# A change to a kernel

A Trainium2 kernel in raw Bass. Each change is traced through the code before it is run; then its result is given, and at the end why.

## The inputs

From the reference program:

~~~python
D_MODEL = 2048
BATCH = 1
SEQ = 512
DEPTH = 1
DEC_BATCH = 8
DEC_SEQ = 8
PAST_LEN = 4096
PAGE_SIZE = 128
HEAD_DIM = 128
N_Q_HEADS = 8
N_KV_HEADS = 2
ATTN_W = N_Q_HEADS * HEAD_DIM
KV_W = N_KV_HEADS * HEAD_DIM
LRU_W = D_MODEL // 2
N_LRU_BLOCKS = 8
LRU_BLOCK = LRU_W // N_LRU_BLOCKS
CONV_W = 4
LRU_C = 8.0
MIX_W = ATTN_W + LRU_W
IN_W = ATTN_W + 2 * KV_W + 2 * LRU_W
D_FF = 4 * D_MODEL
WINDOW = 128
ATTN_BLOCK = WINDOW
N_BUCKETS = 32
MAX_DISTANCE = 128
N_META = 16
EPS = 1e-6
kernel_name = "hymba_griffin_swa_sink_hybrid_step"
_drawn_inputs = setup_inputs
def setup_inputs(seed: int = 0) -> dict:
    key = jax.random.key(seed)
    ks = jax.random.split(key, 32)
    f32 = jnp.float32
    def nrm(k, shape, scale):
        return jax.random.normal(k, shape, f32) * scale
    kv_buf = min(WINDOW, PAST_LEN)
    u = jax.random.uniform(ks[15], (DEPTH, LRU_W), f32, 0.9, 0.999)
    a0 = u ** (1.0 / LRU_C)
    lru_lambda = jnp.log(a0) - jnp.log1p(-a0)
    return {
        "x_prompt": nrm(ks[0], (BATCH, SEQ, D_MODEL), 1.0),
        "x_sample": nrm(ks[1], (DEC_BATCH, DEC_SEQ, D_MODEL), 1.0),
        "cache_k_win": nrm(ks[2], (DEPTH, DEC_BATCH, kv_buf, N_KV_HEADS, HEAD_DIM), 1.0),
        "cache_v_win": nrm(ks[3], (DEPTH, DEC_BATCH, kv_buf, N_KV_HEADS, HEAD_DIM), 1.0),
        "state_conv": nrm(ks[4], (DEPTH, DEC_BATCH, CONV_W - 1, LRU_W), 1.0),
        "state_lru": nrm(ks[5], (DEPTH, DEC_BATCH, LRU_W), 0.5),
        "meta_tokens": nrm(ks[6], (N_META, D_MODEL), 1.0),
        "norm_mix_g": 1.0 + nrm(ks[7], (DEPTH, D_MODEL), 0.02),
        "w_in": nrm(ks[8], (DEPTH, D_MODEL, IN_W), D_MODEL ** -0.5),
        "conv_w": nrm(ks[9], (DEPTH, CONV_W, LRU_W), CONV_W ** -0.5),
        "conv_b": nrm(ks[10], (DEPTH, LRU_W), 0.01),
        "w_gate_a": nrm(ks[11], (DEPTH, N_LRU_BLOCKS, LRU_BLOCK, LRU_BLOCK), LRU_BLOCK ** -0.5),
        "b_gate_a": nrm(ks[12], (DEPTH, LRU_W), 0.01),
        "w_gate_x": nrm(ks[13], (DEPTH, N_LRU_BLOCKS, LRU_BLOCK, LRU_BLOCK), LRU_BLOCK ** -0.5),
        "b_gate_x": nrm(ks[14], (DEPTH, LRU_W), 0.01),
        "lru_lambda": lru_lambda,
        "attn_sinks": nrm(ks[16], (DEPTH, N_Q_HEADS), 1.0),
        "rel_bias": nrm(ks[17], (N_BUCKETS, N_Q_HEADS), 0.5),
        "attn_out_g": 1.0 + nrm(ks[18], (DEPTH, ATTN_W), 0.02),
        "rec_out_g": 1.0 + nrm(ks[19], (DEPTH, LRU_W), 0.02),
        "w_out": nrm(ks[20], (DEPTH, MIX_W, D_MODEL), MIX_W ** -0.5),
        "norm_mlp_g": 1.0 + nrm(ks[21], (DEPTH, D_MODEL), 0.02),
        "w_up": nrm(ks[22], (DEPTH, D_MODEL, D_FF), D_MODEL ** -0.5),
        "w_down": nrm(ks[23], (DEPTH, D_FF, D_MODEL), D_FF ** -0.5),
        "final_norm_g": 1.0 + nrm(ks[24], (D_MODEL,), 0.02),
    }
def setup_inputs(seed=0):
    import zlib
    import numpy as np
    out = dict(_drawn_inputs(seed))
    spreads = {}
    factors = {'b_gate_a': 24.069,
     'b_gate_x': 8.0,
     'attn_sinks': 8.0,
     'attn_out_g': 72.186,
     'rec_out_g': 68.452,
     'norm_mlp_g': 13.315,
     'final_norm_g': 22.616}
    for name, (base, spread) in spreads.items():
        noise = np.random.default_rng([zlib.crc32(name.encode()), seed]).standard_normal(out[name].shape)
        drawn = base * np.exp(spread * noise) if base else spread * noise
        out[name] = __import__('jax').numpy.asarray(drawn.astype(out[name].dtype))
    for name, factor in factors.items():
        out[name] = (out[name] * factor).astype(out[name].dtype)
    return out
~~~

## The kernel

This version passes the check below. Parts that the changes do not touch are left out, as marked.

~~~python
from contextlib import ExitStack
import numpy as np
import concourse.bass as bass
from concourse import mybir
F32 = mybir.dt.float32
F32R = mybir.dt.float32r
ALU = mybir.AluOpType
ACT = mybir.ActivationFunctionType
AX = mybir.AxisListType
P = 128
D_MODEL = 2048
SEQ = 512
# ... lines 13 to 28 left out
T = TP + TS
# ... lines 30 to 32 left out
KT = D_MODEL // P
# ... lines 34 to 45 left out
SLABS_IN = SLABS_REC + SLABS_QKV
SLABS_OUT = KT * 2
S_OUT = SLABS_IN
SLABS = SLABS_IN + SLABS_OUT
G_OUT = 2 * NB + HEADS + 2 * KV
NORM_X, NORM_ALL = (0, T), (META, TA)
# ... lines 52 to 70 left out
UP = D_FF // (2 * P)
DEPTH = KT // 2
DOWN = UP + DEPTH - 1
TILES2 = UP + DOWN
QSLOTS = DEPTH + 1
HW = HA
CW = 4 * HW
def window(v):
    if v < UP:
        return list(range(DEPTH))
    t = v - UP
    return list(range(max(0, t - DEPTH + 1), min(t + 1, UP)))
UP_SLOT = [8, 0, 1, 5, 2, 3, 4, 6]
EARLY = 4
TURN = 4
HEAD = 4
def quad_at(v, j):
    return UP_SLOT[j] if v < UP else (DEPTH - 1 + j) % QSLOTS
def quad_number(v, j):
    return j if v < UP else DEPTH + j
SUMMED = range(1, DEPTH + 1)
def diffs_before(n):
    return 3 * (n - sum(DEPTH + j < n for j in SUMMED))
FIN_BANKS = [(3, 1), (7, 5)]
# ... lines 95 to 98 left out
for _v in range(TILES2):
    W_AT.append(W_AT[-1] + 4 * P * P * len(window(_v)))
EVACS = [7 if _v < UP or _v >= 2 * UP - 1 else 6 for _v in range(TILES2)]
EV = [sum(EVACS[:_v]) for _v in range(TILES2 + 1)]
HOMES = 11
HOME = []
# ... lines 105 to 112 left out
def stores_before(v):
    return sum(HOME[w] == HOME[v] for w in range(min(v, 2 * UP - 1)))
# ... lines 115 to 135 left out
def hymba_layer(nc, weights, x_t, params, consts, rel_bias, onehot, gy_mask, w_gates, cache_kt, cache_v,
# ... lines 137 to 139 left out
    hid_dram = nc.dram_tensor("hid_dram", [UP, P, CW], F32, kind="Internal").ap()
    hid_s = nc.dram_tensor("hid_s", [len(SUMMED), P, CW], F32, kind="Internal").ap()
# ... lines 142 to 185 left out
    part = sb("part", [4, HW], F32, sums_at)
# ... lines 187 to 198 left out
    def home(v):
        b = HOME[v]
        if b < 2:
            return stage[:, b, :, :]
        if b < 5:
            return ramp[:, b - 2, :, :]
        return fin[:, b - 5, :, :] if b < 8 else fin_b[:, b - 8, :, :]
# ... lines 206 to 213 left out
    acc = small("acc", [T])
# ... lines 215 to 255 left out
    ps = ctx.enter_context(nc.psum_tensor("ps", [P, 8, BANK], F32))
# ... lines 257 to 270 left out
    slab_used = sem("slab_used")
# ... lines 272 to 322 left out
    h_stored = sem("h_stored")
# ... lines 324 to 327 left out
    prod_done = sem("prod_done")
    evac = sem("evac")
    s1_ready = sem("s1_ready")
    p4_ready = sem("p4_ready")
# ... lines 332 to 334 left out
    home_stored = [sem(f"home_stored{i}") for i in range(2 + 3)]
    base_landed = [sem(f"base_landed{i}") for i in range(HOMES)]
    rec_head = sem("rec_head")
    u_ready = sem("u_ready")
    hid_landed = sem("hid_landed")
    quad_hi = sem("quad_hi")
    quad_lo = sem("quad_lo")
    diff_ready = sem("diff_ready")
    s_summed = sem("s_summed")
    s_stored = sem("s_stored")
    s_landed = [sem(f"s_landed{i}") for i in range(2)]
    diff_hi = sem("diff_hi")
# ... lines 347 to 365 left out
    def live(buf, k=None):
# ... lines 367 to 388 left out
    def quad_src(n):
        return quad_in[:, (n % 2 if n < DEPTH else 1), :, :]
    def quad_slot(n):
        return UP_SLOT[n] if n < DEPTH else (n - 1) % QSLOTS
    def diff_buf(n):
        if n - DEPTH in (2, 4, 6):
            return diff_b[:, :, :]
        return late[:, n % 2, 0:4, :] if EARLY <= n < DEPTH else diff[:, :, :]
    def quad_formed(v):
        if v == UP - 12:
            return DEPTH
# ... lines 400 to 405 stand in the diff
        return None if v == UP else quad_formed(v)
    def blk_wait(eng, v, b):
        eng.wait_ge(blk_landed[(4 * v + b) % 6], 16 * ((4 * v + b) // 6 + 1))
    block = ctx.enter_context(nc.Block())
    @block.sync
    def _(sp):
        def raw_load(i, slot, wait):
            if wait:
                sp.wait_ge(hi_ready, i * RAW + (slot - 1))
                sp.wait_ge(lo_ready, i * RAW + (slot - 1))
            sp.dma_start(w_raw[:, slot, :], weights_v[i, slot]).then_inc(raw_landed[slot], 16)
# ... lines 417 to 439 left out
        def w_load(v, b):
            if v >= TILES2:
                return
            g = 4 * v + b
            if g >= 6:
                vo, bo = divmod(g - 6, 4)
                sp.wait_ge(wl_ready, 7 * vo + W_FREED[bo])
            elif g == 3:
                sp.wait_ge(hi_ready, SLABS)
                sp.wait_ge(lo_ready, SLABS)
            elif g == 5:
                sp.wait_ge(slab_used, SLABS)
            n = P * P * len(window(v))
            at = W_AT[v] + b * n
            sp.dma_start(w_block(v, b), w_mlp[at:at + n].rearrange("(p n) -> p n", p=P)).then_inc(blk_landed[g % 6], 16)
        def home_flat(v):
            return home(v).rearrange("p b n -> p (b n)")
        def store_hid(v):
            sp.wait_ge(hid_squared, v + 1)
            sp.dma_start(hid_dram[v], home_flat(v)).then_inc(home_stored[HOME[v]], 16)
        def store_sum(v):
            sp.wait_ge(evac, EV[v + 1])
            sp.dma_start(h_dram[(v - UP) % DEPTH], home_flat(v)).then_inc(home_stored[HOME[v]], 16)
        def base_load(v):
            t = v - UP
            if t < DEPTH:
                sp.wait_ge(h_stored, 48 * DEPTH)
            else:
                sp.wait_ge(home_stored[HOME[v - DEPTH]], 16 * (stores_before(v - DEPTH) + 1))
# ... lines 469 to 474 stand in the diff
            if j == 0:
                sp.wait_ge(diff_lo, DEPTH)
            if j - 1 not in SUMMED:
                sp.wait_ge(diff_ready, diffs_before(n))
            sp.wait_ge(home_stored[HOME[j]], 16 * (stores_before(j) + 1))
            if j not in SUMMED:
                sp.dma_start(quad_src(n).rearrange("p b n -> p (b n)"), hid_dram[j]).then_inc(hid_landed, 16)
                return
            sp.dma_start(quad_src(n)[:, 0:3, :].rearrange("p b n -> p (b n)"), hid_dram[j, :, 0:3 * HW]).then_inc(hid_landed, 16)
            if j != 2:
                sp.wait_ge(diff_lo, n if j in (1, 8) else n - 1)
            k = SUMMED.index(j)
            sp.wait_ge(s_stored, 16 * (k + 1))
            sp.dma_start(diff_buf(n).rearrange("p b n -> p (b n)"), hid_s[k]).then_inc(s_landed[j % 2], 16)
        for b in range(4):
            w_load(0, b)
        w_load(1, 0)
        w_load(1, 1)
        for v in range(TILES2):
# ... lines 494 to 500 stand in the diff
                    base_load(2 * UP + t)
            if v == 2 * UP:
                sp.wait_ge(prod_done, 7 * v)
                for t in (4, 5, 6):
                    base_load(2 * UP + t)
            if UP < v <= 2 * UP - 1:
# ... lines 507 to 519 stand in the diff
                hid_load(0)
            if v == UP - 8:
                hid_load(1)
            if UP < v < 2 * UP - 2:
                hid_load(v - UP + 2)
            w_load(v + 2, 0)
            w_load(v + 2, 1)
            if v - 1 in SUMMED:
                k = SUMMED.index(v - 1)
                sp.wait_ge(s_summed, 3 * k + 3)
                sp.dma_start(hid_s[k], diff[:, :, :].rearrange("p b n -> p (b n)")).then_inc(s_stored, 16)
        def y_store(half, f):
            b = 2 * half
            sp.dma_start(y_t[(f - 1) % DEPTH, :, b:b + 2, :], home(2 * UP - 1 + f)[:, b:b + 2, :]).then_inc(stored, 16)
# ... lines 534 to 540 left out
        sp.wait_ge(h_stored, 48 * DEPTH)
        for b in range(2 + 3):
            sp.wait_ge(home_stored[b], 16 * sum(HOME[w] == b for w in range(2 * UP - 1)))
        sp.wait_ge(stored, 16 * (2 + 16 + 3))
    @block.tensor
    def _(pe):
        def products(slot, k, buf, kk, first, last, meta=False):
            c0, width = (0, HALF) if meta else (META, HA)
            wh, wl = w_hi[slot][:, k, :], w_lo[slot][:, k, :]
            for part, (w, lo) in enumerate(((wh, 0), (wh, 1), (wl, 0))):
                for half in range(2):
                    ins = nc.tensor.matmul(ps[:, 2 * buf + half, 0:width], w,
                                           act_tile(lo, kk)[:, c0 + half * width:c0 + (half + 1) * width],
                                           start=first and part == 0, stop=last and part == 2)
            return ins
        def slab(s, slot, buf, k0, first, last, ready=None, meta=False, head=None):
            pe.wait_ge(hi_ready, s + 1)
            pe.wait_ge(lo_ready, s + 1)
            for k in range(SLAB_K):
                if ready is not None:
                    ready(k)
                ins = products(slot, k, buf, k0 + k, first and k == 0, last and k == SLAB_K - 1, meta)
                if k == head:
                    ins.then_inc(rec_head, 1)
            ins.then_inc(slab_used, 1)
        def group(g, s, slot, buf, meta=False):
            pe.wait_ge(group_out, g - 1)
            slab(s, slot, buf, 0, True, False, meta=meta)
            slab(s + 1, slot + 1, buf, 8, False, True, meta=meta)
        def token_sums(*parts, cols=NORM_ALL, bank=7):
            for t, c in enumerate(norm_blocks(cols)[0]):
                for j, part in enumerate(parts):
                    ins = nc.tensor.matmul(ps[:, bank, BANK - 8 + t:BANK - 7 + t], part[:, c:c + P], ones[:, 0:1],
                                           start=j == 0, stop=j == len(parts) - 1)
            ins.then_inc(sums_ready, 1)
        def spread(n, width=TA, bank=5):
            pe.wait_ge(diag_ready, n + 1)
            for i, c in enumerate(range(0, width, BANK)):
                w = min(BANK, width - c)
                ins = nc.tensor.matmul(ps[:, bank + i, 0:w], ones, diag[:, c:c + w], start=True, stop=True)
            ins.then_inc(spread_ready, 1)
        def spread_half(src, bank):
            nc.tensor.matmul(ps[:, bank, 0:HW], ones, src, start=True, stop=True).then_inc(spread_ready, 1)
# ... lines 584 to 614 left out
        slab(4, 0, 0, 0, True, False, meta=True)
# ... lines 616 to 618 left out
        slab(5, 1, 0, 8, False, True, meta=True)
# ... lines 620 to 655 left out
        def scores(u):
# ... lines 657 to 660 left out
            if kind == "prompt":
                k0, nk, _ = keys_of(i)
# ... lines 663 to 742 left out
        with pe.Fori(1, KT // 2 - TURN // 2) as j:
            for b in range(4):
# ... lines 745 to 748 left out
                slab(j * 4 + S_OUT + b, b, b % 2, 8 - 8 * (b % 2), True, True)
        for i in range(SLABS_OUT - 2 * TURN, SLABS_OUT):
            m = i - (SLABS_OUT - 2 * TURN) + KT - TURN
            if m == KT - TURN:
                pe.wait_ge(h_half, m)
            elif m < KT + 2:
                pe.wait_ge(group_out, G_OUT + m - 1)
            else:
                pe.wait_ge(h_ready, m - 5)
            slab(S_OUT + i, i % RING, i % 2, 0 if i < SLABS_OUT - TURN else 8, True, True,
                 head=HEAD if i == SLABS_OUT - 1 else None)
        def bank_free(v, i):
            if v == 0:
                if i < 4:
                    pe.wait_ge(h_ready, KT - 1 + i // 2)
            elif v >= UP and i in SEEDED:
                pe.wait_ge(seeded, 4 * (v - UP) + SEEDED.index(i) + 1)
            elif i == 0:
                pe.wait_ge(s1_ready, v)
            elif i == 2:
                pe.wait_ge(p4_ready, v)
            else:
                at = {1: 1, 3: 2, 4: 4, 5: 5, 6: 7}[i]
                pe.wait_ge(evac, EV[v - 1] + at)
        def product(v, i, quads, opens, closes):
            wh, wl = w_half(v, i, 0), w_half(v, i, 1)
            sow = not (v >= UP and i in SEEDED)
            for j in quads:
                k, slot = j - window(v)[0], quad_at(v, j)
# ... lines 778 to 781 left out
            if closes:
                ins.then_inc(prod_done, 1)
# ... lines 784 to 808 left out
        def unit(v):
# ... lines 810 to 814 left out
            for i in range(7):
                bank_free(v, i)
                pe.wait_ge(wl_ready, 7 * v + i + 1)
                if i == 0:
                    pe.wait_ge(quad_lo, newest + 1)
                if i == 3:
                    pe.wait_ge(diff_lo, newest + 1)
                product(v, i, quads, True, True)
# ... lines 823 to 829 stand in the diff
            unit(v)
        def column_sums(src, half, opens=False):
# ... lines 832 to 852 left out
    def _(act):
        def w_high(s, slot, free=True):
            act.wait_ge(raw_landed[slot % RAW], s * 8 + (16 - 8 * (slot % RAW)))
            if free:
                act.wait_ge(slab_used, s - (RING - 1))
            nc.scalar.activation(w_hi[slot][:, :, :], w_raw[:, slot % RAW, :].rearrange("p (k n) -> p k n", k=SLAB_K),
                                 ACT.Copy).then_inc(hi_ready, 1)
        def root(n, blocks=5, at=nrm):
            act.wait_ge(var_ready, n + 1)
            nc.scalar.activation(at[:, 0, 0:blocks], at[:, 1, 0:blocks], ACT.Sqrt).then_inc(root_ready, 1)
# ... lines 863 to 1047 left out
        def square_h(m, slot):
            act.wait_ge(h_ready, m + 1)
            if isinstance(m, int) and m < 2:
                nc.scalar.activation(sq[:, m, META:T], h_tile(m), ACT.Square).then_inc(h_squared, 1)
            else:
                act.wait_ge(h_added, m - 1)
                nc.scalar.activation(sq[:, slot, META:T], h_tile(m), ACT.Square).then_inc(h_squared, 1)
        def store_h(j):
            act.wait_ge(e21_ready, j + 1)
            at = h_dram[j] if isinstance(j, int) else h_dram[bass.ds(j, 1)].rearrange("o p c -> (o p) c")
            act.dma_start(at[:, 0:HW], h_f[:, bass.ds(j * 2 * TA, HW)]).then_inc(h_stored, 16)
            act.dma_start(at[:, HW:3 * HW], h_f[:, bass.ds(j * 2 * TA + TA, TA)]).then_inc(h_stored, 16)
            act.dma_start(at[:, 3 * HW:CW], part[:, 3, :]).then_inc(h_stored, 16)
# ... lines 1061 to 1068 left out
        def gain_late(n):
            if n == 4:
                act.wait_ge(quad_lo, 4)
                act.wait_ge(diff_ready, 3 * 4)
            elif n == 6:
                act.wait_ge(h_half, KT)
            else:
                act.wait_ge(diff_lo, n - 1)
            act.wait_ge(h_ready, 2 * n + 2)
            dst = (home(0)[:, 0:4:3, :], home(0)[:, 1:3, :]) if n == 6 else (late[:, n % 2, 2:6:3, :], late[:, n % 2, 3:5, :])
            nc.scalar.activation(dst[0], halves(h_tile(2 * n)), ACT.Copy, scale=col("g_mlp", 2 * n)).then_inc(u_ready, 1)
            nc.scalar.activation(dst[1], halves(h_tile(2 * n + 1)), ACT.Copy, scale=col("g_mlp", 2 * n + 1)).then_inc(u_ready, 1)
        def quad_high(n):
            if n < EARLY:
                act.wait_ge(u_ready, 2 * n + 2)
                if n in (1, 2):
                    act.wait_ge(slab_used, SLABS - TURN)
                if n == 3:
                    act.wait_ge(h_stored, 48 * 6)
                    act.wait_ge(e21_ready, 4)
            elif n < DEPTH:
                if n == 4:
                    act.wait_ge(rec_head, 1)
                    act.wait_ge(group_out, G_OUT + KT)
                else:
                    act.wait_ge(slab_used, SLABS)
                if n == DEPTH - 1:
                    act.wait_ge(h_stored, 48 * (DEPTH - 1))
                    act.wait_ge(u_ready, 2 * n)
                    act.wait_ge(quad_lo, n)
                    act.wait_ge(h_ready, KT)
            else:
# ... lines 1101 to 1106 stand in the diff
                nc.scalar.activation(quad[:, quad_slot(n), 0, 0, :], h_tile(2 * n)[:, 0:HW], ACT.Copy,
                                     scale=col("g_mlp", 2 * n))
                nc.scalar.activation(quad[:, quad_slot(n), 0, 1:3, :], halves(h_tile(2 * n + 1)), ACT.Copy,
                                     scale=col("g_mlp", 2 * n + 1)).then_inc(quad_hi, 1)
                return
            nc.scalar.activation(quad[:, quad_slot(n), 0, 0:3, :], quad_src(n)[:, 0:3, :], ACT.Copy).then_inc(quad_hi, 1)
        def diff_high(n):
            if n - DEPTH in SUMMED:
                act.wait_ge(s_landed[n % 2], 16 * ((n - DEPTH + 1) // 2))
            else:
                act.wait_ge(diff_ready, diffs_before(n + 1))
            nc.scalar.activation(quad[:, quad_slot(n), 0, 3:7, :], diff_buf(n), ACT.Copy).then_inc(diff_hi, 1)
        def w_round(v, i):
            if v >= TILES2:
                return
            o = 7 * v + i
            if o >= 3:
                act.wait_ge(prod_done, o - 2)
            else:
                act.wait_ge(slab_used, SLABS - 3 + [0, 1, 3][i])
            if i in (0, 1, 6):
                blk_wait(act, v, {0: 0, 1: 3, 6: 2}[i])
            else:
                act.wait_ge(w_summed, 4 * v + {4: 1, 3: 2, 2: 3, 5: 4}[i])
            nc.scalar.activation(w_half(v, i, 0), w_operand(v, i), ACT.Copy).then_inc(wh_ready, 1)
        def seed(v, i):
            k = SEEDED.index(i)
            if k == 0:
                act.wait_ge(base_landed[HOME[v]], 16 * loads_upto(v))
            if i == 2:
                act.wait_ge(p4_ready, v)
            else:
                act.wait_ge(evac, EV[v - 1] + {1: 1, 5: 5, 6: EVACS[v - 1]}[i])
            nc.scalar.activation(ps[:, i, 0:HW], home(v)[:, {1: 0, 2: 3, 5: 2, 6: 1}[i], :], ACT.Copy,
                                 scale=1.0 if i in (1, 2) else -1.0).then_inc(seeded, 1)
# ... lines 1142 to 1179 stand in the diff
            w_round(v + 1, 1)
# ... lines 1181 to 1186 stand in the diff
        for b in range(3):
            w_high(S_OUT + 4 + b, b)
        square_h(0, 0)
        w_high(S_OUT + 7, 3)
        square_h(1, 1)
        store_h(0)
        gain_h(0)
        quad_high(0)
        diff_high(0)
        with act.Fori(1, KT // 2 - TURN // 2) as j:
            for b in range(2):
                w_high(j * 4 + S_OUT + 4 + 2 * b, 2 * b)
                w_high(j * 4 + S_OUT + 5 + 2 * b, 2 * b + 1)
                square_h(j * 2 + b, b)
            store_h(j)
        gain_h(1)
# ... lines 1203 to 1239 stand in the diff
            if f == 0:
                act.wait_ge(diff_lo, DEPTH + UP)
                nc.scalar.activation(fin_acc[:, :, :], home(v), ACT.Square).then_inc(fin_squared, 1)
            else:
                if f > 1:
                    act.wait_ge(fin_added, f - 1)
                nc.scalar.activation(fin_sq[:, :, :], home(v), ACT.Square).then_inc(fin_squared, 1)
        def gain_fin(f):
            v = 2 * UP - 1 + f
            act.wait_ge(fin_squared, f + 1)
            p = (f - 1) % DEPTH
            nc.scalar.activation(home(v)[:, 0:4:3, :], home(v)[:, 0:4:3, :], ACT.Copy, scale=col("g_fin", 2 * p))\
# ... lines 1252 to 1258 stand in the diff
        v = TILES2 - 1
        for b, at in ((0, 1), (2, 5), (3, 6), (1, 7)):
            act.wait_ge(evac, EV[v] + at)
            nc.scalar.activation(fin_last[:, b, :], home(v)[:, b, :], ACT.Square).then_inc(fin_squared, 1)
        root(4, 6, nrm_b)
# ... lines 1264 to 1268 left out
    def _(pool):
        step = Steps(pool, pool_step)
        def w_low(s, slot, free=True):
            pool.wait_ge(raw_landed[slot % RAW], s * 8 + (16 - 8 * (slot % RAW)))
            pool.wait_ge(hi_ready, s + 1)
            if free:
                pool.wait_ge(slab_used, s - (RING - 1))
            nc.gpsimd.tensor_tensor(w_lo[slot][:, :, :], w_raw[:, slot % RAW, :].rearrange("p (k n) -> p k n", k=SLAB_K),
                                    w_hi[slot][:, :, :].bitcast(F32), ALU.subtract).then_inc(lo_ready, 1)
# ... lines 1278 to 1306 left out
        def add_rec(n, first):
            pool.wait_ge(rec_squared, n + 1)
            if first:
                pool.wait_ge(sums_ready, 1)
                nc.gpsimd.tensor_copy(acc[:, META:T], sq[:, 0, META:T]).then_inc(rec_added, 1)
            else:
                pool.wait_ge(rec_added, n)
                nc.gpsimd.tensor_tensor(acc[:, META:T], acc[:, META:T], sq[:, 0, META:T], ALU.add).then_inc(rec_added, 1)
# ... lines 1315 to 1392 left out
    def _(dve):
        step = Steps(dve, dve_step)
        v = nc.vector
        def diagonals(n, features, cols=NORM_ALL, bank=7, at=nrm, dst=diag):
# ... lines 1397 to 1399 left out
            root, var, r, a = (at[:, i, 0:nb] for i in range(4))
# ... lines 1401 to 1415 left out
        def spread_out(n, dst, cols=NORM_ALL, bank=5):
# ... lines 1417 to 1423 left out
        def rsqrt(n, features, dst, cols=NORM_ALL):
# ... lines 1425 to 1549 left out
        def front(u):
# ... lines 1551 to 1559 left out
            if kind == "prompt":
# ... lines 1561 to 1563 left out
                dst = probs[u % 3][:, :, 0:nk]
            else:
                s_in, bias, sink = ps[:, b0, 0:nk], bias_s[:, i, g, :], col("sink_s", g)
                dst = probs[u % 3][:, 0, 0:nk]
# ... lines 1568 to 1603 left out
        def add_half(i, buf, m, done):
            dve.wait_ge(slab_used, i + (S_OUT + 1))
            v.tensor_tensor(live(half_out), acc_pair(buf), live(rn_att), ALU.mult).then_inc(group_out, 1)
            dve.wait_ge(group_out, m + (G_OUT + 1))
            v.tensor_tensor(h_tile(m), h_tile(m), half_out[:, META:T], ALU.add).then_inc(done, 1)
        def base_sum(j):
            if not isinstance(j, int) or j > 0:
                dve.wait_ge(h_stored, j * 48)
            dve.wait_ge(h_ready, j * 2 + 2)
            v.tensor_tensor(part[:, 3, :], h_f[:, bass.ds(j * 2 * TA + HW, HW)], h_f[:, bass.ds(j * 2 * TA + TA + HW, HW)],
                            ALU.add).then_inc(e21_ready, 1)
        def quad_wait(n):
            if n < DEPTH:
                dve.wait_ge(u_ready, 2 * n + 2)
            else:
                dve.wait_ge(hid_landed, 16 * (n - DEPTH + 1))
        def quad_diff(n):
            quad_wait(n)
            if n >= 1:
                dve.wait_ge(diff_lo, n - 1 if EARLY <= n < DEPTH else n)
            d = diff_buf(n)
            if EARLY <= n < DEPTH and n != 6:
                u = late[:, n % 2]
                a11, a12, a1122, a21 = u[:, 2, :], u[:, 3, :], u[:, 2:5:2, :], u[:, 5:6, :]
            else:
                u = home(0) if n == 6 else quad_src(n)
                a11, a12, a1122, a21 = u[:, 0, :], u[:, 1, :], u[:, 0:3:2, :], u[:, 3:4, :]
            v.tensor_tensor(d[:, 0:2, :], a1122, a21.to_broadcast([P, 2, HW]), ALU.subtract).then_inc(diff_ready, 1)
            dve.wait_ge(diff_ready, diffs_before(n) + 1)
            v.scalar_tensor_tensor(d[:, 2, :], d[:, 1, :], -1.0, a11, ALU.mult, ALU.subtract).then_inc(diff_ready, 1)
            dve.wait_ge(diff_ready, diffs_before(n) + 2)
            v.scalar_tensor_tensor(d[:, 3, :], a12, -1.0, d[:, 2, :], ALU.mult, ALU.subtract).then_inc(diff_ready, 1)
        def quad_low(n):
            dve.wait_ge(quad_hi, n + 1)
            if EARLY <= n < DEPTH:
                hi, lo = (quad[:, quad_slot(n), i] for i in range(2))
                v.scalar_tensor_tensor(lo[:, 0, :], h_tile(2 * n)[:, 0:HW], col("g_mlp", 2 * n), hi[:, 0, :].bitcast(F32),
                                       ALU.mult, ALU.subtract)
                v.scalar_tensor_tensor(lo[:, 1:3, :], halves(h_tile(2 * n + 1)), col("g_mlp", 2 * n + 1),
                                       hi[:, 1:3, :].bitcast(F32), ALU.mult, ALU.subtract).then_inc(quad_lo, 1)
                return
            v.tensor_tensor(quad[:, quad_slot(n), 1, 0:3, :], quad_src(n)[:, 0:3, :], quad[:, quad_slot(n), 0, 0:3, :].bitcast(F32), ALU.subtract)\
                .then_inc(quad_lo, 1)
        def diff_low(n):
            dve.wait_ge(diff_hi, n + 1)
            v.tensor_tensor(quad[:, quad_slot(n), 1, 3:7, :], diff_buf(n),
                            quad[:, quad_slot(n), 0, 3:7, :].bitcast(F32), ALU.subtract).then_inc(diff_lo, 1)
        def w_rest(u, i):
            if u >= TILES2:
                return
            dve.wait_ge(wh_ready, 7 * u + i + 1)
            v.tensor_tensor(w_half(u, i, 1), w_operand(u, i), w_half(u, i, 0).bitcast(F32), ALU.subtract).then_inc(wl_ready, 1)
        def w_sum(u, k):
            if u >= TILES2:
                return
            dst, a, b, waits = [(w_block(u, 0), w_block(u, 0), w_block(u, 1), 1),
                                (w_t2[:, 0:len(window(u)) * P], w_block(u, 0), w_block(u, 2), 2),
                                (w_block(u, 3), w_t2[:, 0:len(window(u)) * P], w_block(u, 3), None),
                                (w_block(u, 1), w_block(u, 1), w_block(u, 2), None)][k]
            if waits is not None:
                blk_wait(dve, u, waits)
            if u == 0 and k == 1:
                dve.wait_ge(slab_used, SLABS - 2)
            if k in (0, 2):
                dve.wait_ge(wl_ready, 7 * u + 1 + k // 2)
            if k in (1, 2):
                dve.wait_ge(w_summed, 4 * u + k)
            v.tensor_tensor(dst, a, b, ALU.add).then_inc(w_summed, 1)
        def hid_sums(j):
            k = SUMMED.index(j)
            dve.wait_ge(hid_squared, j + 1)
            if k:
                dve.wait_ge(s_stored, 16 * k)
            else:
                dve.wait_ge(diff_lo, DEPTH)
            c = home(j)
            v.tensor_tensor(diff[:, 0:2, :], c[:, 0:3:2, :], c[:, 3:4, :].to_broadcast([P, 2, HW]), ALU.subtract)\
                .then_inc(s_summed, 1)
            dve.wait_ge(s_summed, 3 * k + 1)
            v.scalar_tensor_tensor(diff[:, 2, :], diff[:, 1, :], -1.0, c[:, 0, :], ALU.mult, ALU.subtract).then_inc(s_summed, 1)
            dve.wait_ge(s_summed, 3 * k + 2)
            v.scalar_tensor_tensor(diff[:, 3, :], c[:, 1, :], -1.0, diff[:, 2, :], ALU.mult, ALU.subtract).then_inc(s_summed, 1)
        def relu(u):
            dve.wait_ge(evac, EV[u + 1])
            c = home(u)
            for h in range(2):
                ch, r = c[:, 2 * h:2 * h + 2, :], rb[:, META + h * HW:META + (h + 1) * HW]
                ins = v.scalar_tensor_tensor(ch, ch, 0.0, r.rearrange("p (o n) -> p o n", o=1).to_broadcast([P, 2, HW]),
                                             ALU.max, ALU.mult)
            ins.then_inc(relu_ready, 1)
# ... lines 1694 to 1761 stand in the diff
        def fin_add(f):
            dve.wait_ge(fin_squared, f + 1)
            if f > 1:
                dve.wait_ge(fin_added, f - 1)
            v.tensor_tensor(fin_acc[:, :, :], fin_acc[:, :, :], fin_sq[:, :, :], ALU.add).then_inc(fin_added, 1)
        def fin_fold():
            dve.wait_ge(fin_added, 6)
            v.tensor_tensor(fin_sum[:, :, :], fin_acc[:, 0:4:2, :], fin_acc[:, 1:4:2, :], ALU.add).then_inc(fin_summed, 1)
# ... lines 1770 to 1795 left out
        first = SLABS_OUT - 2 * TURN
        def add_att(m):
            i = first + m - (KT - TURN)
            dve.wait_ge(h_half, m)
            add_half(i, i % 2, m, h_half)
        def add_rec(m):
            i = first + TURN + m - (KT - TURN)
            dve.wait_ge(h_half, KT)
            dve.wait_ge(h_ready, m)
            add_scaled(i, i % 2, h_tile(m), h_ready)
        def add_square(m):
            dve.wait_ge(h_squared, m + 1)
            dve.wait_ge(h_added, m)
# ... lines 1809 to 1855 stand in the diff
        dve.wait_ge(sums_ready, 5)
        v.tensor_scalar(var, ps[:, 7, BANK - 8:BANK - 2], 1.0 / D_MODEL, EPS, ALU.mult, ALU.add).then_inc(var_ready, 1)
        dve.wait_ge(var_ready, 5)
        dve.wait_ge(root_ready, 5)
        step(v.reciprocal(r, root))
        step(v.scalar_tensor_tensor(a, var, -0.5, r, ALU.mult, ALU.mult))
        step(v.tensor_tensor(a, a, r, ALU.mult))
        step(v.scalar_tensor_tensor(r, a, 1.5, r, ALU.add, ALU.mult))
# ... lines 1864 to 1870 left out
        for half in (1, 0):
            bank = FIN_BANKS[half][0]
# ... lines 1873 to 1992 left out
~~~

## The check

Each version is built for the chip and then run in the instruction-level simulator with its race detector on. The run must end, and the outputs must be finite and agree with the reference within bounds. A version can fail by a data race, a semaphore race, a deadlock, NaN or inf, wrong values, a read of memory that it has not written, or a refusal by the build. The simulator fills memory that was never written with NaN and refuses most reads of bytes that still belong to an earlier tile.

## Change 1, to the kernel above

~~~diff
--- before.py
+++ after.py
@@ -400,6 +400,12 @@
         if UP <= v < 2 * UP - 1:
             return DEPTH + v - UP + 1
         return None
+    def upper_formed(v):
+        if v == UP - 12:
+            return DEPTH
+        if UP + 2 <= v < 2 * UP - 1:
+            return DEPTH + v - UP + 1
+        return None
     def diff_formed(v):
         if v == UP - 1:
             return DEPTH + 1
@@ -469,6 +475,15 @@
             if HOME[v] < 2:
                 sp.wait_ge(home_stored[HOME[v]], 16 * stores_before(v))
             sp.dma_start(home_flat(v), h_dram[t % DEPTH]).then_inc(base_landed[HOME[v]], 16)
+        def upper_load(j):
+            n = DEPTH + j
+            sp.wait_ge(quad_lo, n)
+            sp.wait_ge(home_stored[HOME[j]], 16 * (stores_before(j) + 1))
+            sp.dma_start(quad_src(n)[:, 0:3, :].rearrange("p b n -> p (b n)"), hid_dram[j, :, 0:3 * HW]).then_inc(hid_landed, 16)
+        def sums_load(j):
+            k = SUMMED.index(j)
+            sp.wait_ge(s_stored, 16 * (k + 1))
+            sp.dma_start(diff_buf(DEPTH + j).rearrange("p b n -> p (b n)"), hid_s[k]).then_inc(s_landed[j % 2], 16)
         def hid_load(j):
             n = DEPTH + j
             sp.wait_ge(quad_lo, n)
@@ -494,7 +509,7 @@
             if v == UP:
                 sp.wait_ge(prod_done, 7 * UP)
                 base_load(UP + 1)
-                hid_load(2)
+                sums_load(2)
             if v == 2 * UP - 1:
                 sp.wait_ge(prod_done, 7 * v)
                 for t in (1, 2, 3):
@@ -507,13 +522,18 @@
                 store_sum(v - 1)
             if v <= UP:
                 w_load(v + 1, 2)
+                if v == UP:
+                    w_load(v + 1, 3)
                 if v >= 1:
                     store_hid(v - 1)
             if UP - 1 <= v < 2 * UP and HOME[v + 1] < 2:
                 base_load(v + 1)
             if v > UP:
                 w_load(v + 1, 2)
-            w_load(v + 1, 3)
+            if v != UP:
+                w_load(v + 1, 3)
+            if v == UP - 1:
+                upper_load(2)
             if v in (UP, UP + 1):
                 base_load(v + 2)
             if v == UP - 14:
@@ -823,7 +843,7 @@
                 if v == 1 and i == 0:
                     pe.wait_ge(diag_ready, 4)
                     spread_half(acc[:, 0:HW], 7)
-                if v == 1 and i == 1:
+                if v == 1 and i == 2:
                     pe.wait_ge(rb_ready, 4)
                     spread_half(acc[:, HW:TA], 7)
         for v in range(TILES2):
@@ -1101,6 +1121,8 @@
                 act.wait_ge(hid_landed, 16 * (n - DEPTH + 1))
                 if n == DEPTH:
                     act.wait_ge(rb_ready, 5)
+                elif n <= DEPTH + 2:
+                    act.wait_ge(prod_done, 7 * (UP - 1) + 3)
                 else:
                     act.wait_ge(prod_done, 7 * (UP if n <= 2 * DEPTH else UP + n - DEPTH - 1))
             if EARLY <= n < DEPTH:
@@ -1142,38 +1164,40 @@
         def square_hid(u):
             act.wait_ge(relu_ready, u + 1)
             nc.scalar.activation(home(u), home(u), ACT.Square).then_inc(hid_squared, 1)
-        def unit(v):
-            n = quad_formed(v)
-            more = UP <= v + 1 < TILES2
+        def first_product(v):
             act.wait_ge(prod_done, 7 * v + 1)
             if v >= 1:
                 act.wait_ge(evac, EV[v - 1] + 2)
             nc.scalar.activation(part[:, 0, :], ps[:, 0, 0:HW], ACT.Copy).then_inc(s1_ready, 1)
-            if v >= 1:
-                w_round(v, 3)
-                w_round(v, 4)
-            if 2 <= v <= UP:
-                square_hid(v - 1)
-            if n is not None:
-                quad_high(n)
-            if v == TILES2 - 1:
-                fin_square(6)
-            if v >= 1:
-                w_round(v, 5)
+        def fourth_product(v):
             act.wait_ge(prod_done, 7 * v + 3)
             if v >= 1:
                 act.wait_ge(evac, EV[v - 1] + 4)
             nc.scalar.activation(part[:, 1, :], ps[:, 2, 0:HW], ACT.Copy).then_inc(p4_ready, 1)
+        def unit(v):
+            n = quad_formed(v)
+            more = UP <= v + 1 < TILES2
+            first_product(v)
+            w_round(v, 3)
+            w_round(v, 4)
+            if 2 <= v <= UP:
+                square_hid(v - 1)
+            if upper_formed(v) is not None:
+                quad_high(n)
+            if v == TILES2 - 1:
+                fin_square(6)
+            w_round(v, 5)
+            fourth_product(v)
             w_round(v, 6)
             if v == 1:
                 square_hid(0)
             if n is not None:
                 diff_high(n)
+            if v == UP - 1:
+                quad_high(DEPTH + 1)
             if 2 * UP <= v < TILES2 - 1:
                 fin_square(v - 2 * UP)
             w_round(v + 1, 0)
-            if v == 0:
-                root(3)
             if more:
                 seed(v + 1, 1)
                 seed(v + 1, 2)
@@ -1181,6 +1205,8 @@
             if more:
                 seed(v + 1, 5)
                 seed(v + 1, 6)
+            if v == UP - 1:
+                quad_high(DEPTH + 2)
             w_round(v + 1, 2)
             if 2 * UP <= v < 2 * UP + 4:
                 gain_fin(v - 2 * UP)
@@ -1203,37 +1229,44 @@
         gain_h(2)
         for i in range(SLABS_OUT - TURN, SLABS_OUT):
             w_high(S_OUT + i, i % RING)
+        diff_high(1)
         quad_high(1)
-        diff_high(1)
         quad_high(2)
+        diff_high(2)
         gain_h(3)
+        w_round(0, 0)
+        quad_high(3)
         square_h(KT - 4, 0)
-        diff_high(2)
-        quad_high(3)
-        w_round(0, 0)
+        w_round(0, 1)
         diff_high(3)
-        square_h(KT - 3, 1)
-        store_h(KT // 2 - 2)
         gain_late(4)
-        w_round(0, 1)
-        square_h(KT - 2, 0)
         gain_late(5)
+        diff_high(4)
+        store_h(6)
+        quad_high(4)
         gain_late(6)
-        quad_high(4)
         w_round(0, 2)
         quad_high(5)
+        diff_high(5)
         quad_high(6)
+        square_h(KT - 3, 1)
+        quad_high(7)
+        gain_late(7)
+        w_round(0, 3)
+        w_round(0, 4)
+        w_round(0, 5)
+        first_product(0)
+        fourth_product(0)
+        diff_high(6)
+        square_h(KT - 2, 0)
+        diff_high(7)
         square_h(KT - 1, 1)
-        quad_high(7)
-        store_h(KT // 2 - 1)
-        diff_high(4)
-        w_round(0, 3)
-        diff_high(5)
-        w_round(0, 4)
-        gain_late(7)
-        diff_high(6)
-        w_round(0, 5)
-        diff_high(7)
+        w_round(0, 6)
+        w_round(1, 0)
+        w_round(1, 1)
+        store_h(7)
+        root(3)
+        w_round(1, 2)
         def fin_square(f):
             v = 2 * UP - 1 + f
             act.wait_ge(evac, EV[v + 1])
@@ -1252,7 +1285,7 @@
                 .then_inc(fin_scaled, 1)
             nc.scalar.activation(home(v)[:, 1:3, :], home(v)[:, 1:3, :], ACT.Copy, scale=col("g_fin", 2 * p + 1))\
                 .then_inc(fin_scaled, 1)
-        for v in range(TILES2):
+        for v in range(1, TILES2):
             unit(v)
         gain_fin(4)
         gain_fin(5)
@@ -1694,68 +1727,77 @@
         def rb_half(h):
             dve.wait_ge(spread_ready, 4 + h)
             v.tensor_copy(rb[:, META + h * HW:META + (h + 1) * HW], ps[:, 7, 0:HW]).then_inc(rb_ready, 1)
-        def unit(u):
-            c = home(u)
-            n, d = quad_formed(u), diff_formed(u)
-            bank = [ps[:, i, 0:HW] for i in range(7)]
-            if u >= 1:
-                w_rest(u, 3)
-            if 2 <= u <= UP:
-                relu(u - 1)
-            if d is not None and d - DEPTH not in SUMMED:
-                quad_diff(d)
+        def bank(i):
+            return ps[:, i, 0:HW]
+        def evac_c11(u):
             dve.wait_ge(prod_done, 7 * u + 2)
             dve.wait_ge(s1_ready, u + 1)
             if u - 2 in SUMMED:
                 dve.wait_ge(s_summed, 3 * (u - 2))
             if u < UP and u >= 2:
                 dve.wait_ge(home_stored[HOME[u]], 16 * stores_before(u))
-            v.tensor_tensor(c[:, 0, :], bank[1], part[:, 0, :], ALU.add).then_inc(evac, 1)
-            if u >= 1:
-                w_rest(u, 4)
-            if n is not None:
-                quad_low(n)
+            v.tensor_tensor(home(u)[:, 0, :], bank(1), part[:, 0, :], ALU.add).then_inc(evac, 1)
+        def evac_u2(u):
+            dve.wait_ge(prod_done, 7 * u + 4)
+            v.tensor_tensor(part[:, 2, :], bank(3), part[:, 0, :], ALU.add).then_inc(evac, 1)
+        def evac_u3(u):
+            dve.wait_ge(prod_done, 7 * u + 5)
+            dve.wait_ge(evac, EV[u] + 2)
+            v.scalar_tensor_tensor(part[:, 3, :], bank(4), -1.0, part[:, 2, :], ALU.mult, ALU.subtract).then_inc(evac, 1)
+        def evac_c22(u):
+            dve.wait_ge(p4_ready, u + 1)
+            v.tensor_tensor(home(u)[:, 3, :], part[:, 1, :], bank(4), ALU.subtract).then_inc(evac, 1)
+        def evac_c12(u):
+            dve.wait_ge(prod_done, 7 * u + 6)
+            dve.wait_ge(evac, EV[u] + 3)
+            v.tensor_tensor(home(u)[:, 2, :], part[:, 3, :], bank(5), ALU.subtract).then_inc(evac, 1)
+        def evac_c22_rest(u):
+            dve.wait_ge(evac, EV[u] + 5)
+            v.tensor_tensor(home(u)[:, 3, :], home(u)[:, 3, :], home(u)[:, 2, :], ALU.subtract).then_inc(evac, 1)
+        def evac_c21(u):
+            dve.wait_ge(prod_done, 7 * u + 7)
+            v.tensor_tensor(home(u)[:, 1, :], part[:, 3, :], bank(6), ALU.subtract).then_inc(evac, 1)
+        def unit(u):
+            n, d = quad_formed(u), diff_formed(u)
+            w_rest(u, 3)
+            if 2 <= u <= UP:
+                relu(u - 1)
             if u == 1:
                 rb_half(0)
-            if u >= 1:
-                w_rest(u, 5)
-            dve.wait_ge(prod_done, 7 * u + 4)
-            v.tensor_tensor(part[:, 2, :], bank[3], part[:, 0, :], ALU.add).then_inc(evac, 1)
+            if d is not None and d - DEPTH not in SUMMED:
+                quad_diff(d)
+            evac_c11(u)
+            w_rest(u, 4)
+            if upper_formed(u) is not None:
+                quad_low(n)
+            w_rest(u, 5)
+            evac_u2(u)
             w_rest(u, 6)
             if n is not None:
                 diff_low(n)
-            if u == 0:
-                dve.wait_ge(h_stored, 48 * DEPTH)
+            if u == UP - 1:
+                quad_low(DEPTH + 1)
             if u == 1:
                 rb_half(1)
                 dve.wait_ge(rb_ready, 5)
                 relu(0)
-            dve.wait_ge(prod_done, 7 * u + 5)
-            dve.wait_ge(evac, EV[u] + 2)
-            v.scalar_tensor_tensor(part[:, 3, :], bank[4], -1.0, part[:, 2, :], ALU.mult, ALU.subtract).then_inc(evac, 1)
-            dve.wait_ge(p4_ready, u + 1)
-            v.tensor_tensor(c[:, 3, :], part[:, 1, :], bank[4], ALU.subtract).then_inc(evac, 1)
-            if u - 1 in SUMMED:
-                hid_sums(u - 1)
+            evac_u3(u)
+            evac_c22(u)
             w_rest(u + 1, 0)
             w_sum(u + 1, 0)
-            if u == 0:
-                diagonals(3, D_MODEL, dst=acc)
             if u == TILES2 - 1:
                 fin_add(6)
                 fin_fold()
-            dve.wait_ge(prod_done, 7 * u + 6)
-            dve.wait_ge(evac, EV[u] + 3)
-            v.tensor_tensor(c[:, 2, :], part[:, 3, :], bank[5], ALU.subtract).then_inc(evac, 1)
+            evac_c12(u)
             w_sum(u + 1, 1)
             w_rest(u + 1, 1)
             if EVACS[u] == 7:
-                dve.wait_ge(evac, EV[u] + 5)
-                v.tensor_tensor(c[:, 3, :], c[:, 3, :], c[:, 2, :], ALU.subtract).then_inc(evac, 1)
-            dve.wait_ge(prod_done, 7 * u + 7)
-            v.tensor_tensor(c[:, 1, :], part[:, 3, :], bank[6], ALU.subtract).then_inc(evac, 1)
+                evac_c22_rest(u)
+            evac_c21(u)
             w_sum(u + 1, 2)
             w_rest(u + 1, 2)
+            if u == UP - 1:
+                quad_low(DEPTH + 2)
             w_sum(u + 1, 3)
             if 2 * UP < u < 2 * UP + 6:
                 fin_add(u - 2 * UP)
@@ -1809,47 +1851,64 @@
             v.tensor_tensor(acc[:, META:T], acc[:, META:T], sq[:, m % 2, META:T], ALU.add).then_inc(h_added, 1)
         for m in range(KT - TURN, KT):
             add_att(m)
-        quad_low(1)
         diff_low(1)
         quad_diff(2)
+        quad_low(1)
         quad_low(2)
         add_rec(KT - 4)
         diff_low(2)
         quad_diff(3)
-        add_square(KT - 4)
+        w_rest(0, 0)
+        w_sum(0, 0)
+        add_rec(KT - 3)
+        w_sum(0, 1)
         quad_low(3)
-        add_rec(KT - 3)
-        base_sum(KT // 2 - 2)
-        w_rest(0, 0)
         diff_low(3)
-        w_sum(0, 0)
-        add_square(KT - 3)
+        base_sum(6)
         quad_diff(4)
         add_rec(KT - 2)
-        w_sum(0, 1)
+        quad_diff(5)
+        add_square(KT - 4)
+        diff_low(4)
         w_rest(0, 1)
-        add_square(KT - 2)
         w_sum(0, 2)
+        add_rec(KT - 1)
+        w_rest(0, 2)
         quad_low(4)
-        add_rec(KT - 1)
-        base_sum(KT // 2 - 1)
-        w_rest(0, 2)
         quad_low(5)
         quad_low(6)
-        diff_low(4)
+        diff_low(5)
+        w_sum(0, 3)
         quad_low(7)
-        quad_diff(5)
+        quad_diff(6)
         w_rest(0, 3)
-        w_sum(0, 3)
-        diff_low(5)
-        quad_diff(6)
         w_rest(0, 4)
+        w_rest(0, 5)
+        add_square(KT - 3)
+        quad_diff(7)
+        diff_low(6)
+        diff_low(7)
+        add_square(KT - 2)
         add_square(KT - 1)
-        diff_low(6)
-        quad_diff(7)
-        w_rest(0, 5)
-        diff_low(7)
-        for u in range(TILES2):
+        evac_c11(0)
+        base_sum(7)
+        w_rest(0, 6)
+        w_rest(1, 0)
+        w_sum(1, 0)
+        diagonals(3, D_MODEL, dst=acc)
+        w_sum(1, 1)
+        w_rest(1, 1)
+        w_sum(1, 2)
+        evac_u2(0)
+        w_rest(1, 2)
+        w_sum(1, 3)
+        dve.wait_ge(h_stored, 48 * DEPTH)
+        evac_u3(0)
+        evac_c22(0)
+        evac_c12(0)
+        evac_c22_rest(0)
+        evac_c21(0)
+        for u in range(1, TILES2):
             unit(u)
         starts, rest = norm_blocks(NORM_HALF[0])
         root, var, r, a = (nrm_b[:, i, 0:6] for i in range(4))
~~~

### Trace

1. Hunks in order.
   - `upper_formed` is added. It gives 8 at v=20 and DEPTH+v-UP+1 for 34..62.
   - SP: `upper_load(j)` and `sums_load(j)` are added. They touch `quad_in`, the diff buffers, `hid_landed` and `s_landed`.
   - SP v=32: `hid_load(2)` becomes `sums_load(2)`. `w_load(v + 1, 3)` moves earlier at v=32. `upper_load(2)` is added at v=31.
   - PE: the second `spread_half` into bank 7 moves from i=1 to i=2 at v=1.
   - ACT `quad_high`: a different `prod_done` wait for n=9 and 10.
   - ACT `unit`: split into `first_product` and `fourth_product`. `quad_high(9)` and `quad_high(10)` move into v=31, and `root(3)` leaves.
   - ACT prologue: reordered and unit 0 unrolled into it. The loop starts at 1.
   - DVE `unit`: split into `evac_*` helpers, `rb_half(0)` moved up, `hid_sums(u - 1)` and the u=0 parts removed.
   - DVE prologue: reordered and unit 0 unrolled. The loop starts at 1.

2. Constants: D_FF = 8192, so UP = 32. KT = 16 and DEPTH = 8. DOWN = 39 and TILES2 = 71. SUMMED is 1..8.

3. Prologue, ACT against DVE: can the new order lock?
   - `gain_late(4)` wants `quad_lo` 4 and `diff_ready` 12. DVE has issued `quad_diff(3)` and `quad_low(3)` before its `quad_diff(4)`, so this closes.
   - `gain_late(5)` wants `diff_lo` 4, from `diff_low(3)`, issued before `quad_diff(5)`.
   - `store_h(6)` wants `e21_ready` 7, from `base_sum(6)`, which stands before `quad_diff(4)`.
   - `diff_high(5)` needs `quad_diff(5)`, which stands before `diff_low(4)`.
   - `quad_high(7)` wants `h_stored` 336 and `u_ready` 14. It also wants `quad_lo` 7 and `h_ready` 16. `store_h(6)`, `gain_late(6)`, `quad_low(6)` and `add_rec(15)` all come earlier.
   - `gain_late(7)` wants `diff_lo` 6, from `diff_low(5)`, placed before `quad_low(7)`. No cycle appears here.

4. Weight rounds for tile 0. `w_round(0, 3)` waits `prod_done` 1 and `w_summed` 2. `w_round(0, 4)` waits 2 and 1, and `w_round(0, 5)` waits 3 and 4. `w_sum(0, 3)` stands ahead of `quad_low(7)` on DVE. The old prologue also had `w_round(0, 5)` before `diff_high(7)`, so products 0 to 2 of tile 0 close without diff 7. The PE `i == 3` wait on `diff_lo` agrees. The exact PE order for v=0 is in lines left out.

5. Squares: are the two `sq` slots reused too soon? `square_h(13)` waits `h_added` 12, `square_h(14)` waits 13 and `square_h(15)` waits 14. DVE gives 13 at `add_square(12)` and 14 at `add_square(13)`. `add_square(14)` follows `diff_low(7)`. ACT runs `diff_high(6)`, `square_h(14)`, `diff_high(7)`, `square_h(15)`. Each slot's reader has signalled before the rewrite.

6. `part[:, 3, :]` at tile 0: `base_sum(7)` waits `h_stored` 336, then `store_h(7)` reads the buffer. `evac_u3(0)` comes after `dve.wait_ge(h_stored, 48 * DEPTH)`, that is 384, so the DMA read has landed. `evac_c11(0)` writes `home(0)` plane 0 after `quad_diff(6)` read it, and DVE's own `diff_ready` waits inside `quad_diff(6)` cover those reads. What else lies at `sums_at` is left out.

7. Bank 7 spread: `rb_half(0)` gives `rb_ready` 4 before `evac_c11(1)`. PE asks for it after product 2 of tile 1. PE's products 0 and 1 do not need the DVE work behind `rb_half(0)`, so this order holds. `rb_half(1)` waits `spread_ready` 5, given at i=2, ahead of `evac_u3(1)`.

8. Removed blocks in DVE `unit`. The u=0 wait on `h_stored` and `diagonals(3, D_MODEL, dst=acc)` reappear in the prologue. `quad_low` for n=9 and 10 reappears at UP-1. The lines `if u - 1 in SUMMED:` / `hid_sums(u - 1)` are removed. Where do they reappear? The new `unit` reads `evac_u3(u)`, `evac_c22(u)`, `w_rest(u + 1, 0)`, `w_sum(u + 1, 0)`, and no added line of any hunk contains `hid_sums`. The hunk replaces the whole old body in which the call stood. The new side has the 77 lines its header announces, so nothing is cut from it.

9. Who else increments `s_summed`? Only the three instructions of `hid_sums(j)` do so in the printed code. A second caller in the left-out lines would have doubled the counts of the passing version, whose waits `3 * k + 1`, `3 * k + 2` and `3 * k + 3` fit exactly one call per j. So after the change `s_summed` stays 0.

10. Who waits on it?
   - DVE `evac_c11(u)`: `if u - 2 in SUMMED: dve.wait_ge(s_summed, 3 * (u - 2))`. u=1 and u=2 give -1 and 0, which are not in SUMMED. u=3 gives 1, so the wait is for 3 with the value at 0.
   - SP at the end of v=2: `v - 1` = 1, k = 0, and `sp.wait_ge(s_summed, 3 * k + 3)` asks for 3.

   Both stop for ever. SP then issues no further weight loads or `store_hid`. DVE issues nothing after `w_rest(3, 3)`, `relu(2)` and this wait, so `evac` stays at EV[3]. PE later blocks on `wl_ready`, and ACT then on `prod_done`.

11. Does anything at v=31 matter earlier? `upper_load(2)`, `quad_high(9)` and the changed `prod_done` wait belong to tile 31, far past tile 3. `sums_load(2)` at v=32 would also need `s_stored`, which nobody reaches.

12. Ranking: the missing `hid_sums` call stops DVE at tile 3 and SP at the end of its tile-2 pass, on every schedule. A memory conflict in the reordered prologue would come sooner, but the printed waits close those checked. The forecast is a hang on `s_summed`, with the waits at 3 and the semaphore at 0.

Verdict before the run: it deadlocks (chance of passing: 2 in 100).

### Result

The version failed with a data race.

~~~text
RaceCondition: Single-core race (core 0)
WRITE(quad_64) without proper synchronization with prior op READ(xact_49) which is PE instruction #4407, but this WRITE is only synchronized with PE instructions through #4354.
Prior Instruction I-3807 :  PE Matmult out=[dt.float32@ps_set+1024:[[4096, 128], [1, 288]]] in=[dt.float32r@xact_49_set+9488:[[18944, 128], [1, 288]], dt.float32r@w_lo3_58_set:[[1024, 128], [1, 128]]] start_tensor_calc=False stop_tensor_calc=False tile_size=(128, 128) tile_position=(0, 0) 
Current Instruction I-16479 : ACT Activation wait:S[diff_ready]>=15 out=[dt.float32r@quad_64_set+8928:[[36288, 128], [1, 1152]]] in=[dt.float32@late_69_set:[[3456, 128], [1, 1152]], 0, 1, 0] func=ActivationFunctionType.Copy  update:S[diff_hi]++1
~~~

## Trying a fix

The ACT write wants `diff_ready` 15, `diffs_before(5)`, so it is `diff_high(4)`: slot 2, high planes 3 to 6, `quad` elements 8928 to 10079. The prior PE op #4407 reads `w_lo3` and `xact` 9488 to 9775 and is likely in output slab 31, whose `k0` is 8. ACT is ordered only through #4354. Its waits up to `w_round(0, 1)` cover `SLABS - 2`, slab 29. Only `quad_high(4)` waits `rec_head`, and the ACT prologue now runs `diff_high(4)` before it. Swapping them back restores that wait without delaying `store_h(6)`. `diff_high(1)` also leads its `quad_high`, but the last `w_high` already waits `SLABS - 4`. Separately, steps 8 to 10 hold: the dropped `hid_sums` call leaves `s_summed` 0, so it returns after `evac_c22(u)`.

~~~diff
--- before.py
+++ after.py
@@ -1242,7 +1242,7 @@
         gain_late(4)
         gain_late(5)
-        diff_high(4)
         store_h(6)
         quad_high(4)
+        diff_high(4)
         gain_late(6)
         w_round(0, 2)
@@ -1784,4 +1784,6 @@
             evac_u3(u)
             evac_c22(u)
+            if u - 1 in SUMMED:
+                hid_sums(u - 1)
             w_rest(u + 1, 0)
             w_sum(u + 1, 0)
~~~

`quad_high(4)` puts `rec_head` ahead of the write. Slab 31 needs `h_ready` 14, from `add_rec(13)`, issued before `quad_diff(4)`, so no cycle forms. `hid_sums(1)` in unit 2 gives `s_summed` 3 before unit 3 and the first sum store. Its input `hid_squared` comes from the same ACT unit. The remaining risk is a conflict in left-out memory placement, such as `part` written earlier by `first_product(0)`. A pass is more likely than not. Chance of passing: 70 in 100.

The patched version passed the check.

The patched version passed, and it was not run on a chip. The patch cures the race: `quad_high(4)`, with its `rec_head` wait, now stands ahead of the write. For this it gives up only the lead of `diff_high(4)` over `store_h(6)` and `quad_high(4)`; apart from the dropped `hid_sums` call, which it puts back, the rest of the change stays. The pass shows the two edits together. No run tested the returned `hid_sums` call alone or showed the hang. That the read is in slab 31 rested partly on left-out lines.

## Why change 1 failed

The rule comes from the message and the Trainium skill's architecture overview: engines run in parallel and only semaphores order them. Before the change, `diff_high(4)` came after `quad_high(4)` and also after `quad_high(5)` to `quad_high(7)`, which wait for `slab_used` to reach `SLABS`. Without that order ACT could overwrite activations that PE has yet to read, so a chip could give wrong results (not run).

The second fault has its own rule: a wait for at least a count passes only if increments to that count are issued, and `hid_sums` holds the only printed ones of `s_summed`.

The trace in hindsight. Step 3 fell short, though what it states holds. It read the new prologue only for cycles ("No cycle appears here") and never asked which waits stood ahead of each moved write. The printed removal of `diff_high(4)` from below `quad_high(7)`, and its insertion above `quad_high(4)`, showed the loss: `diff_high` has no wait of its own on PE's reads. Step 12's "the printed waits close those checked" left this place out.

Steps 8 to 10 found a real second defect: the `hid_sums(u - 1)` call is gone, so waits on `s_summed` for 3 cannot be met. That hang lies at tile 3, after the race, and no run showed it; the patched version puts the call back. Step 12 itself said that a conflict in the prologue would come sooner; its forecast of a hang as the outcome was wrong, since the run ended at the race.

To carry over. When a prologue is reordered, list for each moved write every semaphore wait that used to precede it on its own queue, including those inside neighbouring helpers, and check that the last reads and writes of those bytes on other engines, through any buffer that shares them, are still covered.
